# A change to a kernel

A Trainium2 kernel in raw Bass. Each change is traced through the code before it is run; then its result is given, and at the end why.

## The inputs

From the reference program:

~~~python
D_MODEL = 1024
BATCH = 1
SEQ = 256
DEPTH = 2
GLA_HEADS = 4
GLA_DK = 64
GLA_DV = 128
GLA_KEY = GLA_HEADS * GLA_DK
GLA_VAL = GLA_HEADS * GLA_DV
GATE_RANK = 16
GATE_NORMALIZER = 16.0
CHUNK = 64
CONV_CH = 512
CONV_WIDTH = 31
MIX_WIDTH = GLA_VAL + CONV_CH
IN_COLS = 2 * GLA_KEY + 2 * GLA_VAL + GATE_RANK + 2 * CONV_CH
D_FF = 2816
N_EXPERTS = 8
TOP_K = 2
N_DENSE = (DEPTH + 1) // 2
N_MOE = DEPTH // 2
EPS = 1e-6
kernel_name = "hybrid_gla_conformer_moe_trunk"
_drawn_inputs = setup_inputs
def setup_inputs(seed: int = 0) -> dict:
    key = jax.random.key(seed)
    ks = jax.random.split(key, 24)
    f32 = jnp.float32
    nrm = lambda k, s, sc: jax.random.normal(k, s, f32) * sc
    D = D_MODEL
    return {
        "x": jax.random.normal(ks[0], (BATCH, SEQ, D), f32),
        "ln1_w": 1.0 + nrm(ks[1], (DEPTH, D), 0.02),
        "w_in": nrm(ks[2], (DEPTH, D, IN_COLS), D ** -0.5),
        "w_gate_up": nrm(ks[3], (DEPTH, GATE_RANK, GLA_KEY), GATE_RANK ** -0.5),
        "b_gate": nrm(ks[4], (DEPTH, GLA_KEY), 0.1),
        "gla_norm_w": 1.0 + nrm(ks[5], (DEPTH, GLA_DV), 0.02),
        "conv_w": nrm(ks[6], (DEPTH, CONV_WIDTH, CONV_CH), CONV_WIDTH ** -0.5),
        "conv_b": nrm(ks[7], (DEPTH, CONV_CH), 0.02),
        "cn_w": 1.0 + nrm(ks[8], (DEPTH, CONV_CH), 0.02),
        "cn_b": nrm(ks[9], (DEPTH, CONV_CH), 0.02),
        "w_out": nrm(ks[10], (DEPTH, MIX_WIDTH, D), MIX_WIDTH ** -0.5),
        "ln2_w": 1.0 + nrm(ks[11], (DEPTH, D), 0.02),
        "wd_gate": nrm(ks[12], (N_DENSE, D, D_FF), D ** -0.5),
        "wd_up": nrm(ks[13], (N_DENSE, D, D_FF), D ** -0.5),
        "wd_down": nrm(ks[14], (N_DENSE, D_FF, D), D_FF ** -0.5),
        "w_router": nrm(ks[15], (N_MOE, D, N_EXPERTS), D ** -0.5),
        "we_gate": nrm(ks[16], (N_MOE, N_EXPERTS, D, D_FF), D ** -0.5),
        "we_up": nrm(ks[17], (N_MOE, N_EXPERTS, D, D_FF), D ** -0.5),
        "we_down": nrm(ks[18], (N_MOE, N_EXPERTS, D_FF, D), D_FF ** -0.5),
        "final_norm_w": 1.0 + nrm(ks[19], (D,), 0.02),
    }
def setup_inputs(seed=0):
    import zlib
    import numpy as np
    out = dict(_drawn_inputs(seed))
    spreads = {}
    factors = {}
    for name, (base, spread) in spreads.items():
        noise = np.random.default_rng([zlib.crc32(name.encode()), seed]).standard_normal(out[name].shape)
        drawn = base * np.exp(spread * noise) if base else spread * noise
        out[name] = __import__('jax').numpy.asarray(drawn.astype(out[name].dtype))
    for name, factor in factors.items():
        out[name] = (out[name] * factor).astype(out[name].dtype)
    return out
~~~

## The kernel

This version passes the check below. Parts that the changes do not touch are left out, as marked.

~~~python
from contextlib import ExitStack
import concourse.bass as bass
from concourse import mybir
F32 = mybir.dt.float32
F32R = mybir.dt.float32r
I32 = mybir.dt.int32
U8 = mybir.dt.uint8
ALU = mybir.AluOpType
ACT = mybir.ActivationFunctionType
AX = mybir.AxisListType.X
P = 128
UNIT = 2048
# ... lines 13 to 17 left out
def trunk(nc, x, ln1_w, w_in, w_gate_up, b_gate, gla_norm_w, conv_w, conv_b, cn_w, cn_b, w_out,
          ln2_w, wd_gate, wd_up, wd_down, w_router, we_gate, we_up, we_down, final_norm_w, out):
    _, T, D = x.shape
    L, _, IN_COLS = w_in.shape
    RANK, KEY = w_gate_up.shape[1:]
    DV = gla_norm_w.shape[1]
    TAPS, CH = conv_w.shape[1:]
    VAL = w_out.shape[1] - CH
    HEADS = VAL // DV
    DK = KEY // HEADS
    FF = wd_gate.shape[2]
    NE = w_router.shape[2]
    TT, KD, CT, KT = T // P, D // P, CH // P, KEY // P
    HALF = D // 2
    assert (T, D, DK, DV, KEY, L) == (256, 1024, 64, P, 256, 2) and FF % 512 == 256 and NE == 8
# ... lines 33 to 35 left out
    IN_AT = {"Q": 0, "K": KEY, "CA0": OFF_CA, "CB0": OFF_CB, "CA1": OFF_CA + 256, "CB1": OFF_CB + 256,
# ... lines 37 to 79 left out
    with ctx:
        def sem(name):
            return ctx.enter_context(nc.semaphore(name))
        def on(stack):
            return lambda name, shape, dt=F32: stack.enter_context(nc.sbuf_tensor(name, shape, dt))
# ... lines 85 to 95 left out
        t_hi, t_lo = t_both[:, 0], t_both[:, 1]
        lnw = sb("lnw", [P, D])
        ident = sb("ident", [P, P])
# ... lines 99 to 102 left out
        NPV = KT + 3 * CT + 1
        pv = sb("pv", [P, L * NPV])
# ... lines 105 to 137 left out
        o_sq = qk[:].rearrange("p a k t -> p (a k t)")
# ... lines 139 to 156 left out
        o_ss = sm("o_ss", [P, TT * HEADS])
# ... lines 158 to 171 left out
        xs_hi, y_hi = (t_hi.rearrange("p a b -> p (a b)")[:, D * k:D * (k + 1)] for k in range(2))
        xs_lo, y_lo = (t_lo.rearrange("p a b -> p (a b)")[:, D * k:D * (k + 1)] for k in range(2))
# ... lines 174 to 188 left out
        before = se("before", [P, P])
# ... lines 190 to 194 left out
        WBS = ctx.enter_context(nc.psum_tensor("WBS", [P, 4, 512], F32))
        WB = [WBS[:, i, :] for i in range(4)]
# ... lines 197 to 227 left out
        o_done, o_squared, o_summed, o_rooted, o_inverted, og_ready, o_gated, o_turned, mix_hi, mix_lo = (sem(s) for s in (
            "o_done", "o_squared", "o_summed", "o_rooted", "o_inverted", "og_ready", "o_gated", "o_turned", "mix_hi", "mix_lo"))
# ... lines 230 to 259 left out
        PV_BG, PV_CB, PV_CW, PV_CBB, PV_GN = 0, KT, KT + CT, KT + 2 * CT, KT + 3 * CT
        def param(l, at0, count, k=0):
            return slice(L * at0 + count * l + k, L * at0 + count * l + k + 1)
# ... lines 263 to 270 left out
        def in_bank(name):
            return YB[:, 2 + "QK".index(name), :] if name in "QK" else WB[IN_BANK[name]]
        def turn_bank(j, q):
            return WB[TURN_BANKS[j][q]]
# ... lines 275 to 283 left out
        def conv_operand(i):
            if i == 0:
                return shift_w[:]
            return t_mem[:, i - 1, HEADS * T:(HEADS + CT) * T].rearrange("p (q b v j) -> p q b v j", q=QS, b=4, v=2)
        def conv_bank(l, i):
            return WB[[3, 2, 3][i] if len(ON_PE[l]) == 3 else [3, 2][i]]
# ... lines 290 to 295 left out
        def _(sp):
            def small():
                sp.dma_start(tap_rows[0:2 * TAPS * L, :], conv_w[:, :, 0:2 * P].rearrange("l w (c p) -> (l w) c p", p=P)).then_inc(rows_ready, 16)
                for src, at0, k in ((b_gate, PV_BG, KT), (conv_b, PV_CB, CT), (cn_w, PV_CW, CT), (cn_b, PV_CBB, CT), (gla_norm_w, PV_GN, 1)):
# ... lines 300 to 312 left out
            def load_mixer(l):
                for j, name in enumerate(ORDER[l]):
                    c0 = IN_AT[name]
                    load(BASE[l] + j, w_in[l, :, c0:c0 + 256].rearrange("(k p) c -> p k c", p=P), 8)
# ... lines 317 to 338 left out
            def load_expert(e, item):
                for u, (what, c, part) in enumerate(plan):
# ... lines 341 to 345 left out
                    else:
                        w = wg_v if what == "gate" else wu_v
                        if u in LAST_UNITS:
                            ks = slice(4 * LAST_UNITS.index(u), 4 * LAST_UNITS.index(u) + 4)
# ... lines 350 to 370 left out
        def _(pool):
# ... lines 372 to 376 left out
            step(pool.memset(ident[:], 0.0))
            step(pool.affine_select(out=ident[:], in_=ident[:], compare_op=ALU.not_equal, fill=1.0, base=0,
# ... lines 379 to 391 left out
            for n, s in enumerate(LEVELS[1:]):
# ... lines 393 to 400 left out
                else:
                    step(pool.tensor_copy(mask_f[:, n, :], ident[:]))
# ... lines 403 to 483 left out
        def _(act):
            def hi(n, item=None):
# ... lines 486 to 495 left out
                act.activation(w_hi[:, hi_slot(n, item), :], raw[slot][:], ACT.Copy).then_inc(hi_ready, 1)
# ... lines 497 to 504 left out
            def turned(j, t):
                for g in range(2):
                    q = 2 * t + g
                    act.wait_ge(h_turned, 4 * j + q + 1)
                    act.activation(t_hi[:, 4 * g:4 * g + 4, P * t:P * (t + 1)], turn_bank(j, q).rearrange("p (k t) -> p k t", k=4),
                                   ACT.Copy).then_inc(t_hi_ready, 1)
# ... lines 511 to 518 left out
            def mixer(l):
# ... lines 520 to 526 left out
                    else:
                        act.activation(Dif, Dif, ACT.Exp, scale=1.0 / 16.0).then_inc(decay_ready, 1)
                def v_half(g):
                    if l:
                        after_unit(number_of(l, "V1"))
                        dst, src = v[:, g, :], in_bank(f"V{g}")
                    else:
                        after_unit(number_of(l, f"V{g}"))
                        dst, src = v[:, :, 256 * g:256 * (g + 1)], in_bank(f"V{g}").rearrange("p (t c) -> p t c", t=TT)
                    act.activation(dst, src, ACT.Copy).then_inc(v_ready, 1)
                def coarse(n):
                    act.wait_ge(level_done, 9 * l + n + 1)
                    if l and n == 1:
                        act.wait_ge(zeros_stored, 16 * 2 * TT)
                    s = LEVELS[n]
                    for r in range(2):
                        bank = YB[:, 2 * (n % 2) + r, :]
                        if n == 0:
                            act.activation(attx[:, r].rearrange("p a i -> p (a i)"), bank[:, 0:2 * P], ACT.Copy).then_inc(coarse_read, 1)
                            continue
                        for p0 in range(0, P, 2 * s):
                            act.activation(att[p0:p0 + s, r, :, p0 + s:p0 + 2 * s],
                                           bank.rearrange("p (a i) -> p a i", i=P)[p0:p0 + s, :, p0 // 2:p0 // 2 + s],
                                           ACT.Copy).then_inc(coarse_read, 1)
                def conv_gate(g):
                    after_unit(number_of(l, f"CB{g}"))
                    if g or l:
                        act.wait_ge(cu_ready, 2 * l + g)
                    if g == 0 and l:
                        act.wait_ge(c_silu, CT * l)
                    act.activation(cgate, in_bank(f"CB{g}").rearrange("p (c t) -> p c t", c=2),
                                   ACT.Sigmoid).then_inc(cgate_ready, 1)
                def q_k():
                    after_unit(number_of(l, "Q"))
                    act.activation(qk[:, 1].rearrange("p k t -> p (k t)"), in_bank("Q"), ACT.Copy, scale=DK ** -0.5).then_inc(qk_ready, 1)
                    after_unit(number_of(l, "K"))
                    act.activation(qk[:, 0].rearrange("p k t -> p (k t)"), in_bank("K"), ACT.Copy).then_inc(qk_ready, 1)
                    act.wait_ge(pads_ready, 3 * (l + 1) + 1)
                def gates():
                    act.wait_ge(level_done, 9 * l + 7)
                    after_unit(number_of(l, "G1"))
                    for t in range(TT):
                        act.activation(og[:, 512 * t:512 * (t + 1)], in_bank(f"G{t}"), ACT.Silu).then_inc(og_ready, 1)
                def head_squares():
                    act.wait_ge(o_done, l + 1)
                    for t in range(TT):
                        act.activation(o_sq[:, 512 * t:512 * (t + 1)], WB[t], ACT.Square).then_inc(o_squared, 1)
                def head_roots():
                    act.wait_ge(o_summed, TT * (l + 1))
# ... lines 576 to 583 stand in the diff
                    c = ON_PE[l][i]
                    for h_ in range(2):
                        for j in range(2):
                            rows = slice(64 * h_ + 32 * j, 64 * h_ + 32 * (j + 1))
                            act.activation(acc[rows, c, :], conv_bank(l, i)[64 * j:64 * j + 32, T * h_:T * (h_ + 1)], ACT.Identity,
                                           bias=pv[rows, param(l, PV_CB, CT, c)]).then_inc(conv_placed, 1)
                if l:
                    hi(b + 4)
                    hi(b + 5)
                preload(ACT.Exp)
                if l == 0:
                    act.wait_ge(params_ready, 1)
                act.wait_ge(logit_done, l + 1)
                for k in range(KT):
                    act.activation(Difs[:, 0, k, :], YB[:, 1, T * k:T * (k + 1)], ACT.Abs,
                                   bias=pv[:, param(l, PV_BG, KT, k)]).then_inc(gate_abs, 1)
                act.wait_ge(gate_abs, KT * (l + 1))
                act.activation(Difs[:, 0], Difs[:, 0], ACT.Exp, scale=-1.0).then_inc(gate_exp, 1)
                act.wait_ge(gate_exp, l + 1)
                act.activation(Difs[:, 0], Difs[:, 0], ACT.Ln, bias=1.0).then_inc(gate_ln, 1)
                if l:
                    hi(b + 6)
                else:
                    hi(b + 3)
                    hi(b + 4)
                    hi(b + 5)
                if l == 0:
                    preload(ACT.Sigmoid)
                    conv_gate(0)
                    preload(ACT.Exp)
                    decays(0)
                    decays(1)
                    hi(b + 6)
                    hi(b + 7)
                    q_k()
                    v_half(0)
                    decays(2)
                    hi(b + 8)
                    v_half(1)
                    coarse(0)
                    hi(b + 9)
                    decays(3)
                    coarse(1)
                    hi(b + 10)
                    decays(4)
                    coarse(2)
                    hi(b + 11)
                    preload(ACT.Sigmoid)
# ... lines 632 to 690 left out
                for t in range(TT):
                    tok = slice(P * t, P * (t + 1))
                    act.wait_ge(c_varied, TT * l + t + 1)
                    act.activation(c_rms[:, tok], WB[SQUARE_BANK[t]][:, 0:P], ACT.Sqrt, scale=1.0 / CH, bias=eps[:]).then_inc(c_rooted, 1)
                preload(ACT.Silu)
                for t in range(TT):
                    act.wait_ge(c_scaled, TT * l + t + 1)
                    for c in range(CT):
                        act.activation(by_tile[t][:, c, :], acc[:, c, P * t:P * (t + 1)], ACT.Silu,
                                       scale=pv[:, param(l, PV_CW, CT, c)], bias=pv[:, param(l, PV_CBB, CT, c)]).then_inc(c_silu, 1)
                    act.wait_ge(c_silu, CT * (TT * l + t + 1))
                    act.activation(t_hi[:, HEADS:HEADS + CT, P * t:P * (t + 1)], by_tile[t], ACT.Copy).then_inc(c_hi, 1)
# ... lines 703 to 711 left out
            act.activation(w_hi[:, hi_slot(0), 0:UNIT // 2], raw[0][:, 0:UNIT // 2], ACT.Copy).then_inc(first_half_hi, 1)
            turned(0, 0)
            act.wait_ge(raw_ready[0], 16)
            act.activation(w_hi[:, hi_slot(0), UNIT // 2:], raw[0][:, UNIT // 2:], ACT.Copy).then_inc(hi_ready, 1)
            turned(0, 1)
            act.wait_ge(gr_ready, 16 * L)
            for l in range(L):
                act.activation(gr_hi[:, l], gr_raw[:, l], ACT.Copy).then_inc(small_hi, 1)
# ... lines 720 to 733 left out
            def dense_turn(c, n_free):
# ... lines 735 to 740 left out
                act.activation(dT_hi[:, c % 2].rearrange("p f t -> p (f t)"), YB[:, 0, :] if c == 0 else dact[:], ACT.Copy).then_inc(dT_hi_ready, 1)
# ... lines 742 to 765 left out
            for g in range(2):
                act.wait_ge(gathered, g + 1)
                act.activation(xs_hi[:, 4 * g:4 * g + 4, :], YB[:, 2 + g, :].rearrange("p (k j) -> p k j", k=4), ACT.Copy).then_inc(
                    [xs_half_ready, xs_hi_ready][g], 1)
            def xs_half(g, count):
                act.wait_ge(xg_turned, count)
                act.activation(xs_hi[:, 4 * g:4 * g + 4, :], WB[2 * g].rearrange("p (k j) -> p k j", k=4), ACT.Copy).then_inc(
                    [xs_half_ready, xs_hi_ready][g], 1)
            def y_part():
                act.activation(y_hi, YB[:, 0:2, :].rearrange("p a c -> p (a c)"), ACT.Copy, scale=slot_gate[:]).then_inc(y_hi_ready, 1)
            def expert(i, prev, stored=True):
                preload(ACT.Silu)
                for u in range(N_FF):
                    if u >= 2:
                        hi(MOE0 + u, i)
                    if u == 2 and prev is not None:
                        act.wait_ge(unit_used, i * N_FF + MOE0)
                        if stored:
                            if prev >= 2:
                                act.wait_ge(y_stored, 16 * (prev - 1))
                            act.activation(h[:, prev % 2, :], YB[:, 0:2, :].rearrange("p a c -> p (a c)"), ACT.Copy,
# ... lines 787 to 793 left out
                    for c in range(EC):
                        if TURN[c] + LATER_BY[c] == u:
                            act.wait_ge(eT_done, i * EC + (c + 1))
                            w = 4 if c < EC - 1 else 2
                            act.activation(eT_hi[:, 0:w, :], YB[:, 3, 0:P * w].rearrange("p (f t) -> p f t", f=w), ACT.Copy).then_inc(eT_hi_ready, 1)
                        if GATE_END[c] + LATER_BY[c] == u:
# ... lines 800 to 802 left out
                            act.activation(eg[:, 0:w], WB[c % 2][:, 0:w], ACT.Silu).then_inc(egate_ready, 1)
# ... lines 804 to 817 left out
            for half in range(2):
# ... lines 819 to 822 left out
                act.activation(y_hi[:, HALF * half:HALF * (half + 1)], YB[:, half, :], ACT.Copy, scale=slot_gate[:]).then_inc(end_hi, 1)
# ... lines 824 to 829 left out
            act.activation(h[:, 1, HALF:], h[:, 1, HALF:], ACT.Copy, scale=rstd[:, 1:2]).then_inc(normed, 1)
        @block.vector
        def _(dve):
# ... lines 833 to 839 left out
            def lo_half(n, part):
                slot, _ = slot_use(n)
                cols = slice(1024 * part, 1024 * (part + 1))
# ... lines 843 to 846 left out
            def normalize(j, t):
# ... lines 848 to 860 left out
                for half in range(2):
                    cs = slice(HALF * half, HALF * (half + 1))
                    dve.scalar_tensor_tensor(out=h[:, t, cs], in0=X[:, t, cs], scalar=rstd[:, t:t + 1], in1=weights[:, cs],
                                             op0=ALU.mult, op1=ALU.mult).then_inc([front_normed, normed][half], 1)
            def turned(j, t):
                for g in range(2):
                    q = 2 * t + g
                    dst = (slice(None), slice(4 * g, 4 * g + 4), slice(P * t, P * (t + 1)))
                    dve.wait_ge(t_hi_ready, 4 * j + q + 1)
                    dve.tensor_tensor(t_lo[dst], turn_bank(j, q).rearrange("p (k t) -> p k t", k=4), t_hi[dst].bitcast(F32),
# ... lines 871 to 904 left out
            def mixer(l):
# ... lines 906 to 911 left out
                def add_ahead(i):
                    c = ON_PE[l][i]
                    for h_ in range(2):
                        for j in range(2):
                            dve.wait_ge(conv_placed, 4 * (GROUPS_BEFORE[l] + i) + 2 * h_ + j + 1)
                            rows = slice(64 * h_ + 32 * j, 64 * h_ + 32 * (j + 1))
# ... lines 918 to 933 left out
                def conv(count):
                    for chain, c, w in DVE_CONV[l][done[0]:done[0] + count]:
                        dst = acc_odd[:] if chain != c else acc[:, c, :]
                        before_it = len([1 for a, _, k in DVE_CONV[l] if a == chain and k < w])
                        if w == 0:
                            dve.wait_ge(cu_ready, 2 * l + c // 2 + 1)
                            dve.tensor_scalar(dst, cu[:, c, 0:T], taps[:, l, 0, c:c + 1],
                                              pv[:, param(l, PV_CB, CT, c)], ALU.mult, ALU.add).then_inc(conv_step[chain], 1)
                        elif before_it == 0:
                            dve.tensor_scalar(dst, cu[:, c, w:w + T], taps[:, l, w, c:c + 1], None, ALU.mult).then_inc(conv_step[chain], 1)
                        else:
                            dve.wait_ge(conv_step[chain], STEPS_BEFORE[chain][l] + before_it)
                            dve.scalar_tensor_tensor(out=dst, in0=cu[:, c, w:w + T], scalar=taps[:, l, w, c:c + 1],
                                                     in1=dst, op0=ALU.mult, op1=ALU.add).then_inc(conv_step[chain], 1)
                    done[0] += count
                def differences(n):
                    s = LEVELS[n]
                    Dif = Difs[:, n % 2]
                    if n == 0:
                        dve.wait_ge(cum_ready, l + 1)
                    if n >= 2:
                        dve.wait_ge(qkE_ready, 8 * l + n - 1)
                    if s == P:
                        dve.tensor_tensor(Dif[:, :, 0:P], cum[:, :, P - 1:P].broadcast_to([P, KT, P]), cum[:, :, 0:P],
                                          ALU.subtract).then_inc(dif_ready, 1)
                        return
                    nb = KT * T // (2 * s)
                    blocks = cum[:].rearrange("p k (b s) -> p (k b) s", s=2 * s)
                    dst = Dif.rearrange("p k (b s) -> p (k b) s", s=2 * s)
                    ref = blocks[:, :, s - 1:s].broadcast_to([P, nb, s])
                    dve.tensor_tensor(dst[:, :, 0:s], ref, blocks[:, :, 0:s], ALU.subtract)
                    dve.tensor_tensor(dst[:, :, s:], blocks[:, :, s:], ref, ALU.subtract).then_inc(dif_ready, 1)
                def halves(a, step, s):
                    return bass.AP(a.tensor, a.offset, [list(a.ap[0]), [step + s, 2], [2 * s, KT * T // (2 * s)], [1, s]])
                def decayed(n):
                    s = LEVELS[n]
                    dve.wait_ge(decay_ready, 8 * l + n + 1)
                    if n == 0:
                        dve.wait_ge(qk_ready, 2 * (l + 1))
                    if n >= 2:
                        dve.wait_ge(level_done, 9 * l + n - 1)
                    dve.tensor_tensor(halves(qkE[n % 2], KT * T, s), halves(qk[:], KT * T, s), halves(Difs[:, n % 2], 0, s),
                                      ALU.mult).then_inc(qkE_ready, 1)
                def head_sums(t):
                    dve.wait_ge(o_squared, TT * l + t + 1)
                    dve.tensor_reduce(o_ss[:, HEADS * t:HEADS * (t + 1)], o_sq[:, 512 * t:512 * (t + 1)].rearrange("p (a c) -> p a c", c=DV),
                                      AX, ALU.add).then_inc(o_summed, 1)
                def head_gates():
                    dve.wait_ge(o_rooted, l + 1)
                    dve.reciprocal(o_ss[:], o_ss[:]).then_inc(o_inverted, 1)
                    dve.wait_ge(o_inverted, l + 1)
                    dve.wait_ge(og_ready, 2 * (l + 1))
                    for t in range(TT):
                        for hd in range(HEADS):
                            a = HEADS * t + hd
# ... lines 989 to 1000 stand in the diff
                    if n == COARSE:
                        dve.wait_ge(coarse_read, COARSE_READS[-1] * (l + 1))
                    else:
                        dve.wait_ge(level_read, FINE * l + n - COARSE)
                    bank, s = 2 * (n % 2), LEVELS[n]
                    dst, mask = att[:].rearrange("p r a i -> p (r a) i"), masks[:, n - 1:n, :].broadcast_to([P, 4 * TT, P])
                    src = YB[:, bank:bank + 2, :].rearrange("p r (a i) -> p (r a) i", i=P)
                    if s:
                        dst, mask = (a.rearrange("p q (b w) -> p q b w", w=2 * s)[:, :, :, s:] for a in (dst, mask))
                        src = src[:, :, 0:P // 2].rearrange("p q (b w) -> p q b w", w=s)
                    dve.copy_predicated(dst, mask, src).then_inc(level_read, 1)
                if l:
                    lo(b + 4)
                if l == 0:
                    dve.wait_ge(turned_rows, 2)
                    pv_at = L * TAPS * 2
                    dve.tensor_copy(taps[:].rearrange("p l w c -> p (l w c)"), YB[:, 2, 0:pv_at])
                    ln_at = pv_at + L * NPV
                    dve.wait_ge(small_ready, 16 * 3)
                    dve.tensor_tensor(rt[:], rt_raw[:], YB[:, 2, ln_at:ln_at + KD].unsqueeze(2).broadcast_to([P, KD, NE]),
                                      ALU.mult).then_inc(router_ready, 1)
                    dve.tensor_copy(pv[:], YB[:, 2, pv_at:pv_at + L * NPV]).then_inc(params_ready, 1)
                if l == 0:
                    dve.wait_ge(router_ready, 1)
                dve.wait_ge(gr_done, l + 1)
                dve.tensor_copy(gr_t, YB[0:2 * RANK, 0, 0:T]).then_inc(gr_copied, 1)
                if l == 0:
                    dve.tensor_reduce(ident4[:], ident[:].rearrange("p (s j) -> p j s", s=4), AX, ALU.add).then_inc(ident4_ready, 1)
                lo(b + 5 if l else b + 2)
                dve.wait_ge(logit_done, l + 1)
                dve.wait_ge(gate_abs, KT * (l + 1))
                for k in range(KT):
                    ins = dve.tensor_scalar(cum[:, k, :], YB[:, 1, T * k:T * (k + 1)], pv[:, param(l, PV_BG, KT, k)], 0.0,
                                            ALU.add, ALU.min)
                ins.then_inc(gate_min, 1)
                dve.wait_ge(gate_ln, l + 1)
                dve.wait_ge(gate_min, l + 1)
                dve.tensor_tensor(cum[:], cum[:], Difs[:, 0], ALU.subtract).then_inc(gate_sub, 1)
                dve.wait_ge(gate_sub, l + 1)
                if l == 0:
                    dve.wait_ge(pool_step, 4)
                for k in range(KT):
                    for t in range(TT):
                        c = cum[:, k, P * t:P * (t + 1)]
                        ins = dve.tensor_tensor_scan(c, ones[:], c, 0.0, ALU.mult, ALU.add)
                ins.then_inc(cum_ready, 1)
                if l == 0:
                    lo(b + 3)
                differences(0)
                differences(1)
                if l == 0:
# ... lines 1052 to 1095 left out
                    head_lo(0)
                    head_lo(1)
# ... lines 1098 to 1100 left out
                else:
# ... lines 1102 to 1140 left out
                    head_lo(0)
                    head_lo(1)
# ... lines 1143 to 1147 left out
                for t in range(TT):
                    tok = slice(P * t, P * (t + 1))
                    dve.wait_ge(c_summed, TT * l + t + 1)
                    dve.scalar_tensor_tensor(out=acc[:, :, tok], in0=WB[SUM_BANK[t]][:, 0:P].unsqueeze(1).broadcast_to([P, CT, P]),
                                             scalar=-1.0 / CH, in1=acc[:, :, tok], op0=ALU.mult, op1=ALU.add).then_inc(c_centred, 1)
                lo_half(b + 12, 1)
                for t in range(TT):
                    tok = slice(P * t, P * (t + 1))
                    dve.wait_ge(c_rooted, TT * l + t + 1)
                    dve.reciprocal(c_rms[:, tok], c_rms[:, tok]).then_inc(c_inverted, 1)
                    dve.wait_ge(c_inverted, TT * l + t + 1)
                    dve.tensor_tensor(acc[:, :, tok], acc[:, :, tok], c_rms[:, tok].unsqueeze(1).broadcast_to([P, CT, P]),
                                      ALU.mult).then_inc(c_scaled, 1)
                lo_half(b + 13, 0)
                for t in range(TT):
                    tok = slice(P * t, P * (t + 1))
                    dve.wait_ge(c_hi, TT * l + t + 1)
                    dve.tensor_tensor(t_lo[:, HEADS:HEADS + CT, tok], c_sq.rearrange("p (c t) -> p c t", c=CT)[:, :, tok],
                                      t_hi[:, HEADS:HEADS + CT, tok].bitcast(F32), ALU.subtract).then_inc(c_lo, 1)
# ... lines 1167 to 1175 left out
            for half, made, ready in ((0, first_half_hi, first_half_lo), (1, hi_ready, lo_ready)):
                if half:
                    turned(0, 0)
                part = slice(UNIT // 2 * half, UNIT // 2 * (half + 1))
# ... lines 1180 to 1196 left out
            def dense_act(c, n):
# ... lines 1198 to 1205 left out
                up = WB[0] if c == CHUNKS - 1 else dact[:]
# ... lines 1207 to 1271 left out
            def normalize_half(half):
                cs = slice(HALF * half, HALF * (half + 1))
# ... lines 1274 to 1351 left out
            def xs_part(count):
                for g, ready in enumerate((xs_half_ready, xs_hi_ready)):
                    half = slice(4 * g, 4 * g + 4)
                    dve.wait_ge(ready, count)
                    dve.tensor_tensor(xs_lo[:, half, :], WB[2 * g].rearrange("p (k j) -> p k j", k=4),
# ... lines 1357 to 1363 left out
            for g, ready in enumerate((xs_half_ready, xs_hi_ready)):
                half = slice(4 * g, 4 * g + 4)
# ... lines 1366 to 1369 left out
            dve.tensor_copy(picked[:], WB[1][:, 0:3]).then_inc(picked_ready, 1)
            dve.tensor_copy(mark_r[:, :, 0], mark[:, :, 0])
            dve.wait_ge(counts_done, 1)
            step(dve.tensor_scalar(over[:, 0, :], WB[2][:, 0:NE], float(P), None, ALU.is_gt))
            dve.memset(started[:, 0:1], 0.0).then_inc(eact_ready, 1)
            dve.memset(started[:, 1:2], 0.0).then_inc(quad_added, 1)
            def sum_rows(piece):
                t, rank, half = piece // 4, piece // 2 % 2, piece % 2
                cs = slice(HALF * half, HALF * (half + 1))
# ... lines 1379 to 1408 left out
            def expert(i, prev, stored=True):
                for u in range(N_FF):
# ... lines 1411 to 1421 left out
                    for c in range(EC):
# ... lines 1423 to 1427 left out
                        if UP_END[c] + LATER_BY[c] == u:
# ... lines 1429 to 1431 left out
                            up = WB[2 + c % 2][:, 0:w] if c < EC - 1 else WB[c % 2][:, w:2 * w]
# ... lines 1433 to 1456 left out
            for half in range(2):
                cols = slice(HALF * half, HALF * (half + 1))
# ... lines 1459 to 1461 left out
            for n, r in enumerate((0, 1, 2, 3)):
# ... lines 1463 to 1465 left out
                dve.tensor_tensor(dst, dst, WB[r], ALU.add).then_inc(quad_added, 1)
# ... lines 1467 to 1475 left out
        def _(pe):
# ... lines 1477 to 1484 left out
            def channels_unit(n, bank, between=None):
                hi, lo = (w.rearrange("p (k c) -> p k c", k=KD) for w in unit(n))
                for f in range(2):
# ... lines 1488 to 1490 left out
                    for k in range(KD):
                        cols = slice(P * f, P * (f + 1))
                        pe.matmul(dst, lo[:, k, cols], t_hi[:, k, :], start=(k == 0), stop=False)
                        pe.matmul(dst, hi[:, k, cols], t_hi[:, k, :], start=False, stop=False)
                        ins = pe.matmul(dst, hi[:, k, cols], t_lo[:, k, :], start=False, stop=(k == KD - 1))
                ins.then_inc(unit_used, 1)
            def dense_unit(n, banks):
# ... lines 1498 to 1501 left out
                for f in range(2):
                    for k in range(KD):
                        ins = pe.matmul(banks[:, f, 0:T], lo[:, k, P * f:P * (f + 1)], t_hi[:, k, :], start=False, stop=(k == KD - 1))
                ins.then_inc(unit_used, 1)
            def narrow(dst, both, j):
                for k in range(KD):
# ... lines 1508 to 1510 left out
                    pe.matmul(dst, small, t_hi[:, k, :], start=(k == 0), stop=False)
                    ins = pe.matmul(dst, small, t_lo[:, k, :], start=False, stop=(k == KD - 1))
                return ins
            def tokens_half(n, bank, t, j=None, within=None):
# ... lines 1515 to 1519 left out
                for k in range(KD):
# ... lines 1521 to 1525 left out
                    tok = slice(P * t, P * (t + 1))
# ... lines 1527 to 1530 left out
                    pe.matmul(dst, t_hi[:, k, tok], hi[:, k, :], start=(k == 0), stop=False)
                    pe.matmul(dst, t_hi[:, k, tok], lo[:, k, :], start=False, stop=False)
                    ins = pe.matmul(dst, t_lo[:, k, tok], hi[:, k, :], start=False, stop=(k == KD - 1))
                if t == TT - 1:
                    ins.then_inc(unit_used, 1)
            def tokens_pair(n, bank, t, j=None, within=None):
# ... lines 1537 to 1542 left out
                for k in range(KD):
                    tok = slice(P * t, P * (t + 1))
# ... lines 1545 to 1548 left out
                    pe.matmul(dst, t_hi[:, k, tok], hi[:, :, k, :], start=(k == 0), stop=False)
                    pe.matmul(dst, t_hi[:, k, tok], lo[:, :, k, :], start=False, stop=False)
                    ins = pe.matmul(dst, t_lo[:, k, tok], hi[:, :, k, :], start=False, stop=(k == KD - 1))
# ... lines 1552 to 1556 left out
            def down_half(n, a_hi, a_lo, k0, t, first=False, last=False, between=None):
                hi, lo = (w.rearrange("p (k c) -> p k c", k=2) for w in unit(n))
                tok = slice(P * t, P * (t + 1))
                for k in range(2):
                    if k and between is not None:
                        between()
                    for a, w, s, e in ((a_hi, hi, True, False), (a_hi, lo, False, False), (a_lo, hi, False, True)):
                        for half in range(2):
                            ins = pe.matmul(YB[:, 2 * t + half, :], a[:, k0 + k, tok], w[:, k, HALF * half:HALF * (half + 1)],
# ... lines 1566 to 1570 left out
            def down_unit(n, a_hi, a_lo, k0, first, between=None, late=None):
                hi, lo = (w.rearrange("p (k c) -> p k c", k=2) for w in unit(n))
                for k in range(2):
                    for t in range(TT):
                        tok = slice(P * t, P * (t + 1))
# ... lines 1576 to 1579 left out
                        for a, w, s in ((a_hi, hi, True), (a_hi, lo, False), (a_lo, hi, False)):
                            for half in range(2):
                                ins = pe.matmul(YB[:, 2 * t + half, :], a[:, k0 + k, tok], w[:, k, HALF * half:HALF * (half + 1)],
# ... lines 1583 to 1613 left out
            def turn_x(t, halves):
                for g in halves:
# ... lines 1616 to 1619 left out
                    for k in range(4):
                        c0 = P * (4 * g + k)
                        ins = pe.transpose(turn_bank(3, 2 * t + g)[:, P * k:P * (k + 1)], X[:, t, c0:c0 + P], ident[:])
# ... lines 1623 to 1633 left out
            def turn_h(j, t):
                for g in range(2):
# ... lines 1636 to 1639 left out
                    for k in range(4):
                        ins = pe.transpose(turn_bank(j, q)[:, P * k:P * (k + 1)], h[:, t, P * (4 * g + k):P * (4 * g + k + 1)], ident[:])
# ... lines 1642 to 1645 left out
            def mixer(l):
                b = BASE[l]
                def gate_logits():
                    pe.wait_ge(gr_copied, l + 1)
                    for k in range(KT):
                        ins = pe.matmul(YB[:, 1, T * k:T * (k + 1)], wgu[:, l, P * k:P * (k + 1)], gr_t, start=True, stop=True)
                    ins.then_inc(logit_done, 1)
                def channels(name, **more):
                    channels_unit(number_of(l, name), in_bank(name), **more)
                def tokens(name):
                    tokens_unit(number_of(l, name), in_bank(name))
                def tokens_tile(name, t, j=None, within=None):
                    tokens_half(number_of(l, name), in_bank(name), t, j, within)
                done = [0]
                def conv(count):
                    for i, c, h_, q in PE_CONV[l][done[0]:done[0] + count]:
                        if done[0] == 0:
                            pe.wait_ge(v_ready, 2 * (l + 1))
                        if done[0] % (2 * QS) == 0:
                            if c == 1:
                                pe.wait_ge(shifted_ready[0], 16 * 16 * (FIRST_BEFORE[l] + 1))
                            else:
                                pe.wait_ge(shifted_ready[1], 16 * 16 * (l + 1))
                            pe.wait_ge(shift_w_ready, GROUPS_BEFORE[l] + i + 1)
                            if i == 2:
                                pe.wait_ge(conv_placed, 4 * (GROUPS_BEFORE[l] + 1))
                                pe.wait_ge(conv_added, 4 * (GROUPS_BEFORE[l] + 1))
                        for j in range(2):
                            ins = pe.matmul(conv_bank(l, i)[64 * j:64 * (j + 1), T * h_:T * (h_ + 1)],
                                            conv_operand(i)[:, q, 2 * h_ + j].rearrange("p v j -> p (v j)"),
                                            shifted[:, 4 * (c - 1) + 2 * h_ + j, 4 * q:4 * q + T],
                                            start=(q == 0), stop=(q == QS - 1))
                        done[0] += 1
                        if done[0] % (2 * QS) == 0:
                            ins.then_inc(conv_grouped, 1)
                def gates_tile(t):
                    if t:
                        pe.wait_ge(cu_ready, 2 * (l + 1))
                    else:
                        pe.wait_ge(v_ready, 2 * l + 1)
                    tokens_pair(number_of(l, "G0"), in_bank(f"G{t}"), t)
                def heads():
                    pe.wait_ge(coarse_read, COARSE_READS[-1] * (l + 1))
                    pe.wait_ge(level_read, FINE * (l + 1))
                    pe.wait_ge(og_ready, 2 * (l + 1))
                    pe.wait_ge(v_ready, 2 * (l + 1))
                    for hd in range(HEADS):
                        hp, r = divmod(hd, 2)
                        vs = slice(DV * hd, DV * (hd + 1))
                        pe.matmul(WB[0][:, vs], att[:, r, hp, :], v[:, 0, vs], start=True, stop=True)
                        pe.matmul(WB[1][:, vs], attx[:, r, hp, :], v[:, 0, vs], start=True, stop=False)
# ... lines 1697 to 1708 stand in the diff
                        pe.wait_ge(qk_ready, 2 * (l + 1))
                    if n < 8:
                        pe.wait_ge(qkE_ready, 8 * l + n + 1)
                        src = qkE[n % 2]
                    else:
                        src = qk
                    if 2 <= n < COARSE + 2:
                        pe.wait_ge(coarse_read, COARSE_READS[-1] * l + COARSE_READS[n - 2])
                    elif n >= 2:
                        pe.wait_ge(level_read, FINE * l + n - 1 - COARSE)
                    if n == 0:
                        pairs = [(hp, hp, slice(0, P), slice(P, T)) for hp in range(2)]
                    else:
                        pairs = [(2 * t + hp, hp, slice(P * t, P * (t + 1)), slice(P * t, P * (t + 1))) for t in range(TT) for hp in range(2)]
                    for place, hp, js, is_ in pairs:
                        for r in range(2):
                            rows = slice(DK * r, DK * (r + 1))
                            bank = YB[:, 2 * (n % 2) + r, :]
                            queries, width = src[rows, 1, hp, is_], P
                            if 1 <= n < 8:
                                queries, width = queries.rearrange("p (b w) -> p b w", w=2 * LEVELS[n])[:, :, LEVELS[n]:], P // 2
                            ins = pe.matmul(bank[:, P * place:P * place + width], src[rows, 0, hp, js], queries, start=True, stop=True)
                    ins.then_inc(level_done, 1)
                if l == 0:
                    def unread_ones(count):
                        for _ in range(count):
                            pe.matmul(YB[:, 0, 0:P], ident[:], ones[:], start=True, stop=True)
                    unread_ones(2)
                    pe.wait_ge(first_lnw_ready, 16)
                    pe.transpose(YB[:, 1, 0:KD], lnw[0:KD, 0:P], ident[0:KD, 0:KD]).then_inc(first_lnw_turned, 1)
                    unread_ones(1)
                    pe.wait_ge(first_lnw_columns, 1)
                    for k in range(KD):
                        ins = pe.transpose(YB[:, 2 + k // 4, P * (k % 4):P * (k % 4 + 1)], lnw[:, P + k:P + k + 1].broadcast_to([P, P]), ident[:])
                    ins.then_inc(first_lnw_spread, 1)
                    unread_ones(3)
                    turn_h(0, 0)
                    unread_ones(4)
                    turn_h(0, 1)
                    unread_ones(3)
                if l:
                    tokens_pair(number_of(l, "V0"), in_bank("V0"), 0, 2, within=lambda: turn_h(2, 1))
                else:
                    tokens_tile("V0", 0, 0)
                if l == 0:
                    pe.wait_ge(small_hi, L)
                    pe.wait_ge(small_lo, L)
                narrow(YB[0:2 * RANK, 0, 0:T], gr_both[:, l], 2 * l).then_inc(gr_done, 1)
                if l == 0:
# ... lines 1758 to 1792 left out
                pe.wait_ge(mix_hi, 2 * (l + 1))
                pe.wait_ge(mix_lo, 2 * (l + 1))
                def channel_sums(g):
                    pe.wait_ge(acc_summed, 2 * l + g + 1)
                    for t in range(TT):
                        ins = pe.matmul(WB[SUM_BANK[t]][:, 0:P], ones[:], acc_sum[:, g, P * t:P * (t + 1)], start=(g == 0), stop=(g == 1))
                        if g:
                            ins.then_inc(c_summed, 1)
                down_unit(b + N_IN, t_hi, t_lo, 0, True, between=lambda: channel_sums(0), late=lambda: channel_sums(1))
                for t in range(TT):
                    pe.wait_ge(c_squared, TT * l + t + 1)
                    for c in range(CT):
                        ins = pe.matmul(WB[SQUARE_BANK[t]][:, 0:P], ones[:], c_sq[:, T * c + P * t:T * c + P * (t + 1)],
                                        start=(c == 0), stop=(c == CT - 1))
                    ins.then_inc(c_varied, 1)
                down_unit(b + N_IN + 1, t_hi, t_lo, 2, False)
                last_two(2 * l + 1, b + N_IN + 2, [(t_hi, t_lo, HEADS), (t_hi, t_lo, HEADS + 2)])
            def turn_params():
                pe.wait_ge(rows_ready, 16 * 7)
                at0 = 0
                for rows, n in ((tap_rows[:], L * TAPS * 2), (pv_rows[:], L * NPV + KD)):
                    pe.transpose(YB[:, 2, at0:at0 + n], rows[0:n, :], ident[0:n, 0:n]).then_inc(turned_rows, 1)
                    at0 += n
            def turn_shift_rows():
                pe.wait_ge(shift_rows_ready, 16 * L * QS * 2)
                n = 24 * QS
                for l in range(L):
                    ins = pe.transpose(YB[:, 3, n * l:n * (l + 1)], shift_rows[0:n, l, :], ident[0:n, 0:n])
# ... lines 1821 to 1824 left out
            tokens_pair(n, WB[0], 0, 1, within=lambda: turn_h(1, 1))
            tokens_pair(n, WB[1], 1, 1)
            n += 2
            for c in range(1, CHUNKS):
# ... lines 1829 to 1831 left out
                if c == 1:
                    pe.wait_ge(added, TT)
                    pe.wait_ge(dact_ready, 1)
                    for f in range(2):
                        for t in range(TT):
                            ins = pe.transpose(YB[:, 0, T * f + P * t:T * f + P * (t + 1)],
                                               dact[:, 256 * t + P * f:256 * t + P * (f + 1)], ident[:])
# ... lines 1839 to 1845 left out
                else:
                    channels_unit(n + 1, WB[0])
# ... lines 1848 to 1855 left out
            def unread(count):
                hi, _ = unit(MOE0, 0)
                for _ in range(count):
                    pe.matmul(WB[0], hi[:, 0:P], hi[:, 0:512], start=True, stop=True)
# ... lines 1860 to 1871 left out
            pe.matmul(WB[2][:, 0:NE], ones[:], ch[:, 0, :], start=True, stop=False)
            pe.matmul(WB[2][:, 0:NE], ones[:], ch[:, 1, :], start=False, stop=True).then_inc(counts_done, 1)
            unread(3)
            def gather(g, bank):
                for k in range(4):
                    cs = slice(P * (4 * g + k), P * (4 * g + k + 1))
# ... lines 1878 to 1880 left out
            def scatter(r, bank):
                t, half = divmod(r, 2)
                cs = slice(HALF * half, HALF * (half + 1))
                tok = slice(P * t, P * (t + 1))
                pe.matmul(bank, selT[:, tok], y_hi[:, cs], start=True, stop=False)
                pe.matmul(bank, selT[:, tok], y_lo[:, cs], start=False, stop=True).then_inc(scattered, 1)
# ... lines 1887 to 1897 left out
            for t in range(TT):
                ins = pe.matmul(WB[1][:, 0:3], sel[:, t, :].bitcast(F32), mark[:, t, :], start=(t == 0), stop=(t == TT - 1))
            ins.then_inc(selT_done, 1)
            def expert(i, prev, stored=True):
                for u, (what, c, part) in enumerate(plan):
# ... lines 1903 to 1906 left out
                    if what != "down":
                        k0 = 4 * (LAST_UNITS.index(u) if u in LAST_UNITS else part)
                        hi, lo = (w.rearrange("p (k c) -> p k c", k=4) for w in (hi, lo))
                        bank = WB[(0 if what == "gate" or u in LAST_UNITS else 2) + c % 2]
# ... lines 1911 to 1944 left out
                    if u in TURN:
                        tc = TURN.index(u)
                        pe.wait_ge(eact_ready, i * EC + (tc + 2))
                        for f in range(4 if tc < EC - 1 else 2):
                            ins = pe.transpose(YB[:, 3, P * f:P * (f + 1)], eact[:, P * f:P * (f + 1)], ident[:])
# ... lines 1950 to 1956 left out
                    if u == LAST_UNITS[0]:
                        pe.wait_ge(xg_ready, i * 16 + 16)
                        for g in range(2):
                            for k in range(4):
                                ins = pe.transpose(WB[2 * g][:, P * k:P * (k + 1)], xg[:, P * (4 * g + k):P * (4 * g + k + 1)], ident[:])
# ... lines 1962 to 1970 left out
            for half in range(2):
                pe.wait_ge(end_hi, half + 1)
                pe.wait_ge(end_lo, half + 1)
                for t in range(TT):
                    scatter(2 * t + half, WB[2 * t + half])
# ... lines 1976 to 1991 left out
~~~

## The check

Each version is built for the chip and then run in the instruction-level simulator with its race detector on. The run must end, and the outputs must be finite and agree with the reference within bounds. A version can fail by a data race, a semaphore race, a deadlock, NaN or inf, wrong values, a read of memory that it has not written, or a refusal by the build. The simulator fills memory that was never written with NaN and refuses most reads of bytes that still belong to an earlier tile.

## Change 1, to the kernel above

~~~diff
--- before.py
+++ after.py
@@ -576,8 +576,8 @@
                     act.activation(o_ss[:], o_ss[:], ACT.Sqrt, scale=1.0 / DV, bias=eps[:]).then_inc(o_rooted, 1)
                 def head_hi():
                     act.wait_ge(o_turned, l + 1)
-                    for g in range(2):
-                        act.activation(t_hi[:, 2 * g:2 * g + 2, :].rearrange("p h t -> p (h t)"), WB[g], ACT.Copy,
+                    for t in range(TT):
+                        act.activation(t_hi[:, 0:HEADS, P * t:P * (t + 1)], WB[t].rearrange("p (h t) -> p h t", h=HEADS), ACT.Copy,
                                        scale=pv[:, param(l, PV_GN, 1)]).then_inc(mix_hi, 1)
                 def place(i):
                     act.wait_ge(conv_grouped, GROUPS_BEFORE[l] + i + 1)
@@ -989,12 +989,13 @@
                             gate = og.rearrange("p (t g c) -> p g t c", g=2, t=TT)[:, hd // 2, t, DV * (hd % 2):DV * (hd % 2 + 1)]
                             ins = dve.scalar_tensor_tensor(out=o_sq[:, DV * a:DV * (a + 1)], in0=WB[t][:, DV * hd:DV * (hd + 1)],
                                                            scalar=o_ss[:, a:a + 1], in1=gate, op0=ALU.mult, op1=ALU.mult)
-                    ins.then_inc(o_gated, 1)
-                def head_lo(g):
-                    dve.wait_ge(mix_hi, 2 * l + g + 1)
-                    dve.scalar_tensor_tensor(out=t_lo[:, 2 * g:2 * g + 2, :].rearrange("p h t -> p (h t)"),
-                                             in0=WB[g], scalar=pv[:, param(l, PV_GN, 1)],
-                                             in1=t_hi[:, 2 * g:2 * g + 2, :].rearrange("p h t -> p (h t)").bitcast(F32),
+                        ins.then_inc(o_gated, 1)
+                def head_lo(t):
+                    dve.wait_ge(mix_hi, 2 * l + t + 1)
+                    tok = slice(P * t, P * (t + 1))
+                    dve.scalar_tensor_tensor(out=t_lo[:, 0:HEADS, tok],
+                                             in0=WB[t].rearrange("p (h t) -> p h t", h=HEADS), scalar=pv[:, param(l, PV_GN, 1)],
+                                             in1=t_hi[:, 0:HEADS, tok].bitcast(F32),
                                              op0=ALU.mult, op1=ALU.subtract).then_inc(mix_lo, 1)
                 def level_read_out(n):
                     dve.wait_ge(level_done, 9 * l + n + 1)
@@ -1697,12 +1698,11 @@
                         ins = pe.matmul(WB[1][:, vs], att[:, r, 2 + hp, :], v[:, 1, vs], start=False, stop=True)
                     ins.then_inc(o_done, 1)
                 def turn_heads():
-                    pe.wait_ge(o_gated, l + 1)
-                    for hd in range(HEADS):
-                        for t in range(TT):
+                    for t in range(TT):
+                        pe.wait_ge(o_gated, TT * l + t + 1)
+                        for hd in range(HEADS):
                             a = HEADS * t + hd
-                            c0 = T * (hd % 2) + P * t
-                            ins = pe.transpose(WB[hd // 2][:, c0:c0 + P], o_sq[:, DV * a:DV * (a + 1)], ident[:])
+                            ins = pe.transpose(WB[t][:, P * hd:P * (hd + 1)], o_sq[:, DV * a:DV * (a + 1)], ident[:])
                     ins.then_inc(o_turned, 1)
                 def level(n):
                     if n == 0:
~~~

### Trace

1. Hunks in order.
 - `head_hi` (ScalarE): the loop over head pairs `g` becomes a loop over token tiles `t`. It reads `WB[t]` as [128, 4, 128], writes `t_hi[:, 0:HEADS, P*t:P*(t+1)]`, and still increments `mix_hi` twice.
 - `head_gates` (VectorE): `ins.then_inc(o_gated, 1)` moves one level in, so there are two increments per layer instead of one.
 - `head_lo` (VectorE): its argument is now `t`. It reads `WB[t]` and `t_hi[:, 0:HEADS, tok]`, writes `t_lo[:, 0:HEADS, tok]`, and waits `mix_hi` at `2 * l + t + 1`.
 - `turn_heads` (TensorE): `t` is now the outer loop with one `o_gated` wait per tile. The destination is `WB[t][:, P*hd:P*(hd+1)]`. `o_turned` is still incremented once.

2. Sizes. The assertion gives T = 256, P = 128, KEY = 256 and DK = 64, so HEADS = 4 and TT = 2. A bank holds 512 fp32 per partition, and four transposes of 128 columns fill it exactly: hd = 0 takes 0:128, hd = 3 takes 384:512. Both t = 0 and t = 1 fill their whole bank, so each column that ScalarE and VectorE later read has been written.

3. `o_gated` count. The statement now sits beside `for hd in range(HEADS)`, inside `for t`. At t = 0, `ins` is the hd = 3 instruction (a = 3); at t = 1 it is a = 7. For l = 0 the values are 1 and 2; for l = 1 they are 3 and 4. The waits `TT * l + t + 1` are 1, 2, 3, 4. All increments come from VectorE in queue order and nothing printed clears the semaphore, so each wait belongs to one increment. The other places that could wait on `o_gated` are among omitted lines; no printed line outside the diff uses it except its creation.

4. Does the increment on hd = 3 cover hd = 0 to 2? The Trainium skill's VectorE page says the next operation does not start until the pipe empties if it is held, and that a later one may start earlier if not held; it warns that a dependent same-engine operation needs a wait. Here the consumer is TensorE and it waits on the completion of the last of four in a strict FIFO. The four operations have the same 128-column shape and quadrant, all start at partition 0, and the last writes different columns from the first three. Each streams through one in-order datapath, so the last cannot finish its writes ahead of an earlier one. The earlier coverage of eight by one increment is now coverage of four by each.

5. PE running ahead: does the tile 0 transpose overwrite something VectorE still needs? With `o_gated` = 1, PE writes `WB[0]`. VectorE may then be at t = 1, reading `in0=WB[t][:, DV * hd:DV * (hd + 1)]`, which is `WB[1]`. The t = 0 reads of `WB[0]` ended before the increment. The two engines are on different banks, so there is no bank × quadrant collision. In the former layout `WB[0]` would have received both tiles, and so would `WB[1]`; the new bank choice by `t` is what makes the early start legal.

6. Does ScalarE still read `WB[0]` or `WB[1]` for squares then? `head_squares` increments `o_squared` per tile. `head_sums(t)` waits it, then gives `o_summed`. `head_roots` waits `o_summed` at `TT * (l + 1)` and `head_gates` waits `o_rooted`. Both Square reads have therefore finished before any gate product.

7. `o_sq` under the overlap. At t = 0 PE reads columns DV*0 to DV*4, that is 0:512, for a = 0..3. VectorE at t = 1 writes a = 4..7, columns 512:1024. These are disjoint. PE reads 512:1024 only after `o_gated` reaches 2 (4 in layer 1). A later writer of the alias `qk`, `q_k` for l = 1, waits a layer 1 unit by `after_unit(number_of(l, "Q"))`; those matmuls follow the layer 0 transposes, and TensorE matmuls complete in program order.

8. `o_turned`: `ins` after both loops is t = 1, hd = 3. TensorE finishes in issue order, so `act.wait_ge(o_turned, l + 1)` covers all eight transposes in both banks. The count stays one per layer.

9. Data mapping. Transposing `o_sq[:, DV*a:DV*(a+1)]` with a = 4t + hd gives value channels on partitions and the 128 tokens of tile t in columns. It lands at `WB[t]` columns 128*hd. `rearrange("p (h t) -> p h t", h=HEADS)` maps those to head hd, token within the tile. The target `t_hi[:, hd, P*t:...]` is head slot hd, tokens 128t onward. Formerly head hd, tile t passed through `WB[hd // 2]` at T*(hd%2)+P*t to the same `t_hi` element. For hd = 2, t = 1: formerly bank 1 column 128, slot 2 token 128; now bank 1 column 256, slot 2 token 128. The values match.

10. Operand legality. ScalarE reads a contiguous PSUM bank, writes SBUF with row step T, and takes a [128, 1] scale. `turned` writes the same strided form, `t_hi[:, 4*g:4*g+4, P*t:...]` from a rearranged bank. VectorE has one PSUM tensor input and one SBUF tensor input of shape [128, 4, 128] and an SBUF output of that shape; all start at partition 0. `.bitcast(F32)` on that `t_hi` slice form appears in VectorE's `turned`.

11. hi and lo against each other. ScalarE t = 0 reads `WB[0]` and gives `mix_hi` = 2l+1. VectorE `head_lo(0)` waits exactly that, then reads `WB[0]` while ScalarE is on `WB[1]`: separate banks. `head_lo(1)` waits 2l+2 before reading `WB[1]` and the second half of `t_hi`. Its first half was written under 2l+1. No pair shares bytes unordered.

12. Readers after. PE waits `mix_hi` and `mix_lo` at `2 * (l + 1)`, both tiles, before `down_unit` reads `t_hi` and `t_lo`, and before `channel_sums` may reuse banks. Full counts cover either split. Old readers of `t_hi[:, 0:HEADS]` include unit matmuls; the write still follows the same `o_turned`, and `HEADS:HEADS + CT` columns used by `conv_operand` are not touched.

13. Deadlock: is there a cycle from the earlier wait? PE waits on VectorE's t = 0, whose waits (`o_rooted`, `o_inverted`, `og_ready`) precede the loop and are unchanged. VectorE's t = 1 products wait on nothing from PE. `head_lo` calls with 0 and 1 match `mix_hi` order.

14. Weighing. The riskiest new access is the tile 0 transpose into `WB[0]` while VectorE works on tile 1. It is closed by `pe.wait_ge(o_gated, TT * l + t + 1)` together with the destination `WB[t]`, which keeps the engines on different banks and `o_sq` halves. Counts, layout and shapes agree. The residual doubt is a hidden use of `o_gated`. The forecast is that the version passes.

Verdict before the run: it passes the check (chance of passing: 92 in 100).

### Result

The version passed the check. It also gave the right result on a Trainium2 chip.

## Why change 1 passed

A near version failed with a data race:

~~~text
PsumBankConflict: PSUM bank conflict (core 0): PE WRITE(WBS) and the earlier DVE READ(WBS) both use PSUM bank 5, partitions 0-31, and nothing orders them: the earlier instruction is DVE instruction #119 and engine PE is only synchronized with DVE instructions through #115.
[cut]
~~~

From that version to this one:

~~~diff
--- before.py
+++ after.py
@@ -577,6 +577,6 @@
                 def head_hi():
                     act.wait_ge(o_turned, l + 1)
-                    for g in range(2):
-                        act.activation(t_hi[:, 2 * g:2 * g + 2, :].rearrange("p h t -> p (h t)"), WB[g], ACT.Copy,
+                    for t in range(TT):
+                        act.activation(t_hi[:, 0:HEADS, P * t:P * (t + 1)], WB[t].rearrange("p (h t) -> p h t", h=HEADS), ACT.Copy,
                                        scale=pv[:, param(l, PV_GN, 1)]).then_inc(mix_hi, 1)
                 def place(i):
@@ -991,9 +991,10 @@
                                                            scalar=o_ss[:, a:a + 1], in1=gate, op0=ALU.mult, op1=ALU.mult)
                         ins.then_inc(o_gated, 1)
-                def head_lo(g):
-                    dve.wait_ge(mix_hi, 2 * l + g + 1)
-                    dve.scalar_tensor_tensor(out=t_lo[:, 2 * g:2 * g + 2, :].rearrange("p h t -> p (h t)"),
-                                             in0=WB[g], scalar=pv[:, param(l, PV_GN, 1)],
-                                             in1=t_hi[:, 2 * g:2 * g + 2, :].rearrange("p h t -> p (h t)").bitcast(F32),
+                def head_lo(t):
+                    dve.wait_ge(mix_hi, 2 * l + t + 1)
+                    tok = slice(P * t, P * (t + 1))
+                    dve.scalar_tensor_tensor(out=t_lo[:, 0:HEADS, tok],
+                                             in0=WB[t].rearrange("p (h t) -> p h t", h=HEADS), scalar=pv[:, param(l, PV_GN, 1)],
+                                             in1=t_hi[:, 0:HEADS, tok].bitcast(F32),
                                              op0=ALU.mult, op1=ALU.subtract).then_inc(mix_lo, 1)
                 def level_read_out(n):
@@ -1702,6 +1703,5 @@
                         for hd in range(HEADS):
                             a = HEADS * t + hd
-                            c0 = T * (hd % 2) + P * t
-                            ins = pe.transpose(WB[hd // 2][:, c0:c0 + P], o_sq[:, DV * a:DV * (a + 1)], ident[:])
+                            ins = pe.transpose(WB[t][:, P * hd:P * (hd + 1)], o_sq[:, DV * a:DV * (a + 1)], ident[:])
                     ins.then_inc(o_turned, 1)
                 def level(n):
~~~

The easiest place to break is the early start of `turn_heads`. After `o_gated` counts tile 0, TensorE transposes while VectorE may still be in its t = 1 products, each reading `in0=WB[t][:, DV * hd:DV * (hd + 1)]`, which is `WB[1]`. The destination `WB[t][:, P * hd:P * (hd + 1)]` keeps tile 0's four transposes in `WB[0]`. `WB[1]` is written only after the second count.

The near version had the same early increment but wrote `WB[hd // 2]`, so at t = 0 the heads hd = 2 and 3 went into `WB[1]`. Its message reports a PE write and an earlier DVE read of WBS in one bank, with PE synchronized through #115 while the read is #119. Likely #115 is the a = 3 product and #119 the a = 7 one: four products apart, the length of one tile. Bank 5 is likely `WB[1]`.

The deciding rule is in the message, that nothing orders the two accesses to one bank. The Trainium skill's PSUM page agrees: two engines on one bank and 32-partition quadrant at once raise an error, whatever the columns. The kernel before the change also wrote `WB[hd // 2]`; there one increment after both tiles and `pe.wait_ge(o_gated, l + 1)` protected it.

The trace in hindsight. Step 5 decided it: tile 0 writes `WB[0]` while tile 1 products read `WB[1]`, and the step names the former bank layout as the unsafe one, which the near version's message bears out. Step 9's columns recount correctly: hd = 2, t = 1 was bank 1 column 128 and is now bank 1 column 256.

Step 7 leaned on the body of `after_unit`, which is left out, and step 4 inferred in-order completion from the FIFO queue. The passing run settles the doubt in step 14 about a hidden use of `o_gated` as far as the check goes; the right result on the chip is a separate observation.

To carry over. When one completion count is split per tile so that TensorE starts earlier, check that each tile's PSUM writes stay out of every bank that VectorE is still reading for the tiles not yet counted.
